# A change to a kernel

A Trainium2 kernel in Tile. Each change is traced through the code before it is run; then its result is given, and at the end why.

## The inputs

From the reference program:

~~~python
D_MODEL = 1024
BATCH = 1
SEQ = 512
DEPTH = 1
DEC_BATCH = 8
DEC_SEQ = 8
PAST_LEN = 1024
PAGE_SIZE = 128
CHUNK = 128
A_WIDTH = D_MODEL
A_GROUPS = 8
A_GDIM = A_WIDTH // A_GROUPS
N_HEADS = 16
HEAD_DIM = 64
N_KV_HEADS = 4
Q_PER_KV = N_HEADS // N_KV_HEADS
WINDOW = 128
N_BUCKETS = 32
MAX_DISTANCE = 128
D_FF = -(-8 * D_MODEL // (3 * 256)) * 256
DEEPNORM_ALPHA = (2 * DEPTH) ** 0.25
DEEPNORM_BETA = (8 * DEPTH) ** -0.25
LN_EPS = 1e-5
NEG_INF = -1e30
O_U = 0
O_V = O_U + A_WIDTH
O_Q = O_V + A_WIDTH
O_K = O_Q + N_HEADS * HEAD_DIM
O_VV = O_K + N_KV_HEADS * HEAD_DIM
O_G = O_VV + N_KV_HEADS * HEAD_DIM
IN_WIDTH = O_G + 2 * D_MODEL
kernel_name = "hybrid_gmlp_swa_sink_decoder_step"
_drawn_inputs = setup_inputs
def setup_inputs(seed: int = 0) -> dict:
    key = jax.random.key(seed)
    ks = jax.random.split(key, 24)
    f32 = jnp.float32
    nrm = lambda k, shp, sc: jax.random.normal(k, shp, f32) * sc
    return {
        "x_prompt": nrm(ks[0], (BATCH, SEQ, D_MODEL), 1.0),
        "x_sample": nrm(ks[1], (DEC_BATCH, DEC_SEQ, D_MODEL), 1.0),
        "cache_swa_k": nrm(ks[2], (DEPTH, DEC_BATCH, WINDOW, N_KV_HEADS, HEAD_DIM), 1.0),
        "cache_swa_v": nrm(ks[3], (DEPTH, DEC_BATCH, WINDOW, N_KV_HEADS, HEAD_DIM), 1.0),
        "rel_bias": nrm(ks[4], (N_BUCKETS, N_HEADS), 0.5),
        "w_in": nrm(ks[5], (DEPTH, D_MODEL, IN_WIDTH), D_MODEL ** -0.5),
        "ln_v_g": 1.0 + nrm(ks[6], (DEPTH, A_WIDTH), 0.05),
        "ln_v_b": nrm(ks[7], (DEPTH, A_WIDTH), 0.02),
        "w_s": nrm(ks[8], (DEPTH, A_GROUPS, CHUNK, CHUNK), CHUNK ** -0.5),
        "b_s": 1.0 + nrm(ks[9], (DEPTH, A_GROUPS, CHUNK), 0.1),
        "sinks": nrm(ks[10], (DEPTH, N_HEADS), 0.5),
        "w_pa": nrm(ks[11], (DEPTH, A_WIDTH, D_MODEL), A_WIDTH ** -0.5),
        "w_pb": nrm(ks[12], (DEPTH, N_HEADS * HEAD_DIM, D_MODEL), (N_HEADS * HEAD_DIM) ** -0.5),
        "w_o": nrm(ks[13], (DEPTH, D_MODEL, D_MODEL), DEEPNORM_BETA * D_MODEL ** -0.5),
        "ln1_g": 1.0 + nrm(ks[14], (DEPTH, D_MODEL), 0.05),
        "ln1_b": nrm(ks[15], (DEPTH, D_MODEL), 0.02),
        "w_gate": nrm(ks[16], (DEPTH, D_MODEL, D_FF), D_MODEL ** -0.5),
        "w_up": nrm(ks[17], (DEPTH, D_MODEL, D_FF), D_MODEL ** -0.5),
        "w_down": nrm(ks[18], (DEPTH, D_FF, D_MODEL), DEEPNORM_BETA * D_FF ** -0.5),
        "ln2_g": 1.0 + nrm(ks[19], (DEPTH, D_MODEL), 0.05),
        "ln2_b": nrm(ks[20], (DEPTH, D_MODEL), 0.02),
    }
def setup_inputs(seed=0):
    import zlib
    import numpy as np
    out = dict(_drawn_inputs(seed))
    spreads = {}
    factors = {'ln_v_b': 2.873,
     'b_s': 3.162,
     'sinks': 27.002,
     'ln1_b': 2.772,
     'ln2_b': 2.951,
     'rel_bias': 3.268}
    for name, (base, spread) in spreads.items():
        noise = np.random.default_rng([zlib.crc32(name.encode()), seed]).standard_normal(out[name].shape)
        drawn = base * np.exp(spread * noise) if base else spread * noise
        out[name] = __import__('jax').numpy.asarray(drawn.astype(out[name].dtype))
    for name, factor in factors.items():
        out[name] = (out[name] * factor).astype(out[name].dtype)
    return out
~~~

## The kernel

This version passes the check below. Parts that the changes do not touch are left out, as marked.

~~~python
import math
from contextlib import ExitStack
import numpy as np
import concourse.bacc as bacc
import concourse.bass as bass
import concourse.tile as tile
from concourse import mybir
from concourse.bass_utils import run_bass_kernel_spmd
F32 = mybir.dt.float32
F32R = mybir.dt.float32r
I32 = mybir.dt.int32
AF = mybir.ActivationFunctionType
ALU = mybir.AluOpType
AX = mybir.AxisListType
P = 128
D = 1024
KC = D // P
NP = 512
NS = 64
NT = NP + NS
HB = NT // 2
NB = NP // P
H = 16
HD = 64
G = 4
DB = 8
DS = 8
W = 128
SK = W + DS
DFF = 2816
FC = DFF // P
# ... lines 32 to 34 left out
NBKT = 32
# ... lines 36 to 38 left out
    half = NBKT // 2
# ... lines 40 to 52 left out
    col = W + np.arange(DS * SK)
# ... lines 54 to 58 left out
HALVES = ((0, 0, HB), (1, HB, NT))
EARLY = ((0, 0, 2 * P), (1, 2 * P, NT))
class Builder:
    def __init__(self, ctx, tc, I, O):
        self.tc, self.nc, self.I, self.O = tc, tc.nc, I, O
        pool = lambda name, bufs, **k: ctx.enter_context(tc.tile_pool(name=name, bufs=bufs, **k))
        self.pk = pool("pk", 1)
        self.px = pool("px", 1)
        self.pc = pool("pc", 22)
        self.pr = pool("pr", 5)
        self.ps_ = pool("psg", 4)
        self.pt = pool("pt", 2)
        self.praw = pool("praw", 3)
        self.phi = pool("phi", 4)
        self.plo = pool("plo", 4)
# ... lines 74 to 79 stand in the diff
        return self.pr.tile([P] + shape, dt, tag="r", name=name)
    def SG(self, name):
        return self.ps_.tile([P, NT], F32, tag="sg", name=name)
    def PS(self, name):
        return self.pp.tile([P, 2, 512], F32, tag="ps", name=name)
    def bank(self, name):
        return self.pb.tile([P, 512], F32, tag="b", name=name)
    def ST(self, n, name):
        return self.pst.tile([P, n], F32, tag=name, name=name)
    def split(self, hi, lo, src):
        self.nc.scalar.copy(out=hi, in_=src)
        return self.nc.vector.tensor_tensor(out=lo, in0=src, in1=hi.bitcast(F32), op=ALU.subtract)
    def fetch(self, n, parts=1):
        while len(self.raws) <= min(n, self.I["wall"].shape[0] - 1):
            i = len(self.raws)
            raw = self.praw.tile([P, 1024], F32, tag="raw", name=f"raw{i}")
            for w in range(parts):
                s = slice(w * 1024 // parts, (w + 1) * 1024 // parts)
                self.nc.sync.dma_start(out=raw[:, s], in_=self.I["wall"][i][:, s])
            self.raws.append(raw)
    def convert(self, n, parts=1, roomy=()):
        while len(self.pieces) <= min(n, self.I["wall"].shape[0] - 1):
            i = len(self.pieces)
            self.fetch(i + 2)
            if i in roomy:
                hi, lo = (self.C([1024], F32R, f"{x}{i}") for x in ("hi", "lo"))
            else:
                hi = self.phi.tile([P, 1024], F32R, tag="hi", name=f"hi{i}")
                lo = self.plo.tile([P, 1024], F32R, tag="lo", name=f"lo{i}")
            for w in range(parts):
                s = slice(w * 1024 // parts, (w + 1) * 1024 // parts)
                self.last_split = self.split(hi[:, s], lo[:, s], self.raws[i][:, s])
            self.pieces.append((hi, lo))
    def unit(self, a, parts=1, ahead=1):
        n = self.unit_no
        self.unit_no += 1
        self.convert(n + ahead, parts)
        f = lambda t: t.rearrange("p (a b) -> p a b", a=a)
        return tuple(f(t) for t in self.pieces[n])
    def weight_group(self):
# ... lines 120 to 130 stand in the diff
            k = len(ops)
            hi = self.phi.tile([P, 1024], F32R, tag="hi", name=f"ghi{n}_{k}")
            lo = self.plo.tile([P, 1024], F32R, tag="lo", name=f"glo{n}_{k}")
            self.last_split = self.split(hi[:, :w], lo[:, :w], src[:, :w])
            for i, x in enumerate(names):
                ops[x] = tuple(q(y, i).rearrange("p (c m) -> p c m", c=4) for y in (hi, lo))
        sub = lambda e, out, x, y: e.tensor_tensor(out=out, in0=x, in1=y, op=ALU.subtract)
        def sums():
# ... lines 139 to 153 stand in the diff
            xh, xl = act(c)
            on = {} if first else {"skip_group_check": True}
            self.mm(out, wh[:, c], xh, first and c == 0, False, **on)
            self.mm(out, wh[:, c], xl, False, False, **on)
            self.mm(out, wl[:, c], xh, False, last and c == 3, **on)
    def mm(self, out, l, r, start, stop, **more):
        self.last_mm = self.nc.tensor.matmul(out, l, r, start=start, stop=stop, **more)
    def fm(self, ps, u, act, blocks=HALVES, ks=range(KC)):
        wh, wl = u
        for k in ks:
            xh, xl = act(k)
            for w, xs in ((wh, (xh, xl)), (wl, (xh,))):
                for b, t0, t1 in blocks:
                    for i, x in enumerate(xs):
                        self.mm(
                            (ps[b] if isinstance(ps, list) else ps[:, b])[:, : t1 - t0], w[:, k, :], x[:, t0:t1],
                            k == 0 and w is wh and i == 0, k == KC - 1 and w is wl,
                        )
    def tm(self, out, act, wh, wl, t, first, last):
        xh, xl, xs = act
        if t < NB:
            s = slice(t * P, (t + 1) * P)
            self.mm(out, xh[:, s], wh, first, False)
            self.mm(out, xh[:, s], wl, False, False)
            self.mm(out, xl[:, s], wh, False, last)
        else:
            self.mm(out, xs, wh, first, False)
            self.mm(out, xs, wl, False, last)
# ... lines 182 to 184 left out
    def stats(self, st, z, n, half):
        if half == 0:
            st = self.pst.tile([P, 12], F32, tag="lnst", name="lnst", bufs=6)
        self.nc.vector.bn_stats(
            out=st[:n, 6 * half : 6 * half + 6], in_=z[:n, 512 * half : 512 * half + 512])
        return st
    def layer_norm(self, st, z, n, g, b):
        nc = self.nc
        mv = self.ST(2, "lnmv")
        r = self.ST(1, "lnr")
        nc.vector.bn_aggr(out=mv[:n], in_=st[:n].rearrange("p (a b) -> p a b", a=2))
        self.rstd(mv, r, n)
        nc.vector.scalar_tensor_tensor(
            out=z[:n], in0=z[:n], scalar=mv[:n, 0:1], in1=g[:n], op0=ALU.subtract, op1=ALU.mult)
        nc.vector.scalar_tensor_tensor(
            out=z[:n], in0=z[:n], scalar=r[:n], in1=b[:n], op0=ALU.mult, op1=ALU.add)
    def bcast(self, dst, src):
        self.nc.sync.dma_start(out=dst, in_=src.to_broadcast([P, src.shape[-1]]))
    def build(self):
        psum = lambda name, bufs: self.tc.tile_pool(
            name=name, bufs=bufs, space=bass.MemoryType.PSUM, reuse_waits="tile")
# ... lines 206 to 217 stand in the diff
        nc = self.nc
        self.ident = self.pk.tile([P, P], F32, name="ident")
        ones = self.SG("ones")
        nc.gpsimd.memset(ones[:, :P], 1.0)
        nc.vector.memset(ones[:, P : P + 1], 1.0)
        nc.scalar.copy(out=ones[:, P + 1 : P + 2], in_=ones[:, P : P + 1])
        nc.gpsimd.affine_select(
            out=self.ident[:], in_=ones[:, :P], pattern=[[1, P]], compare_op=ALU.is_equal,
# ... lines 226 to 231 left out
        ps = self.bank("warm")
        for _ in range(10):
            self.mm(ps, z[:, :P], z[:], True, True)
    def load_x(self):
        nc, xT = self.nc, self.I["xT"]
# ... lines 237 to 239 left out
        self.fetch(0, parts=2)
# ... lines 241 to 247 left out
    def xact(self, k):
        return self.X[:, k, :NT], self.X[:, k, NT:]
# ... lines 250 to 301 left out
        nc.scalar.copy(out=self.kraw[:, c, :], in_=ps[:, 1, HB - 192 : HB])
# ... lines 303 to 322 left out
    def values(self, between):
# ... lines 324 to 328 left out
        for t in range(NB + 1):
# ... lines 330 to 344 left out
            else:
                nc.scalar.copy(out=vout[:NS, 256:512], in_=o[NS:])
                nc.vector.tensor_tensor(
                    out=self.avS[:NS], in0=o[:NS], in1=vout[:NS, 256:512], op=ALU.add)
                self.new_rows("swa_v_sample", self.avS)
    def new_rows(self, name, rows):
        o = self.O[name]
        for b in range(DB):
            self.nc.sync.dma_start(out=o[b, W - DS :], in_=rows[DS * b : DS * b + DS])
# ... lines 354 to 365 stand in the diff
        nc = self.nc
        q0 = n * P
        sc = self.PS(f"sc{g}_{n}")
        for r in range(4):
            q = self.qs[2 * g + r // 2][:, r % 2, q0 : q0 + P]
            s = slice(q0 - P if n else 0, q0 + P if n else 2 * P)
            o = sc[:, r // 2, 256 * (r % 2) : 256 * (r % 2) + 256]
            self.mm(o, q, self.kt[g][:, 0, s], True, False)
            self.mm(o, q, self.kt[g][:, 1, s], False, True)
# ... lines 375 to 387 left out
        st = self.ST(16, "att")
        nm, rs, es, rec = (st[:, 4 * i : 4 * i + 4] for i in range(4))
        nc.vector.tensor_reduce(out=nm, in_=sel, axis=AX.X, op=ALU.max, negate=True)
        sg = self.sinks[:, 4 * g : 4 * g + 4]
# ... lines 392 to 405 left out
        po = self.bank(f"pT{g}_{n}")
# ... lines 407 to 409 left out
        pt = self.R([2, 512], F32R, f"pt{g}_{n}")
# ... lines 411 to 423 left out
        po = self.bank(f"po{g}_{n}")
# ... lines 425 to 429 left out
        nc.scalar.copy(out=bot[:HD, :512], in_=po[HD:])
# ... lines 431 to 451 left out
    def sample_scores(self, kc):
        nc = self.nc
        S = self.C([DB, SK], F32, "samS")
# ... lines 455 to 466 left out
        st = self.ST(32, "satt")
# ... lines 468 to 474 left out
        nc.scalar.activation(out=es, in_=nm, func=AF.Exp, bias=self.sink_p[:, 0:1])
        nc.vector.tensor_tensor(out=rs, in0=rs, in1=es, op=ALU.add)
        nc.vector.reciprocal(out=rec, in_=rs)
        nc.vector.tensor_tensor(
            out=S[:], in0=S[:], in1=rec.unsqueeze(2).to_broadcast([P, DB, SK]), op=ALU.mult)
        return S
    def sample_turn(self, S):
        nc = self.nc
        f32c = lambda s, n: self.C(s, F32, n)
# ... lines 484 to 505 stand in the diff
            for b in range(DB):
                self.mm(o[:, b], vc[b // 4][:, b % 4, HD * g : HD * g + HD], pT[:, b, 32 * g : 32 * g + 32],
                        False, b == DB - 1)
        for g, o in enumerate(outs):
            for r in range(4):
                i = r % 2
                dst = self.yB[g][HD * i : HD * i + HD, r // 2, NP:].rearrange("p (b t) -> p b t", b=DB)
                src = o.rearrange("p b (r t) -> p b r t", r=4)[:, :, r]
# ... lines 514 to 517 left out
    def projections_and_attention(self):
        nc = self.nc
        self.X = self.px.tile([P, KC, 2 * NT], F32R, tag="x", name="X")
        self.XS = self.C([KC, P], F32R, "XS")
        misc = self.misc = self.C([1152], F32, "misc")
        self.kraw = misc[:, :384].rearrange("p (c t) -> p c t", c=2)
        self.Z = self.C([G, 4, 32], F32, "Z")
        self.kt, self.qs, self.u, self.T = [], {}, [], []
# ... lines 526 to 529 left out
        tiles = [self.PS(f"ps0_{c}") for c in range(2)]
# ... lines 531 to 553 left out
        self.yB = []
# ... lines 555 to 560 left out
        for i, (g, n) in enumerate(blocks):
# ... lines 562 to 573 left out
            waiting = g, n, turned
# ... lines 575 to 582 left out
        S, vc = self.sample
        turned = self.sample_turn(S)
        self.sample_rest = lambda: self.sample_values(vc, *turned)
    def run(self, gen):
        for _ in gen:
            pass
    def column_tile(self, kind, c):
        ps = self.PS(f"ps{kind}{c}")
        u = self.unit(KC)
        self.fm(ps, u, self.xact, ks=range(7))
        yield
        self.fm(ps, u, self.xact, ks=range(7, KC))
# ... lines 595 to 604 left out
    def small_tables(self):
        nc, misc = self.nc, self.misc
        self.cmask = misc[:, 384:512].bitcast(I32)
        one = self.SG("one")
# ... lines 609 to 617 left out
        self.bcast(self.sinks, self.I["sinks"])
        nc.sync.dma_start(out=self.sink_p[:, 0:1], in_=self.I["sinks_p"])
        nc.gpsimd.tensor_scalar_mul(self.nsinks, self.sinks, -1.0)
        nc.gpsimd.tensor_scalar_mul(self.sink_p[:, 1:2], self.sink_p[:, 0:1], -1.0)
        m = one[:, 256:264]
        nc.gpsimd.affine_select(
            out=m, in_=one[:, :DB], pattern=[[-DS, DB]], compare_op=ALU.is_ge, fill=0.0, base=0,
            channel_multiplier=1)
# ... lines 626 to 637 stand in the diff
        lnb = self.C([D], F32, "lnvb")
        self.bcast(lng[:], self.I["ln_v_g"])
        self.bcast(lnb[:], self.I["ln_v_b"])
        ws = self.C([8, P], F32, "ws")
        nc.sync.dma_start(out=ws[:], in_=self.I["wsT"])
        nc.gpsimd.affine_select(
            out=ws[:], in_=ws[:], pattern=[[0, 8], [1, P]], compare_op=ALU.is_ge, fill=0.0, base=0,
# ... lines 645 to 651 stand in the diff
                out=wd[DS * b : DS * b + DS, :, DS * b : DS * b + DS], in_=self.I["wsT"][:DS, :, :DS])
        nc.gpsimd.affine_select(
            out=wd[:NS], in_=wd[:NS], pattern=[[0, 8], [1, NS]], compare_op=ALU.is_ge, fill=0.0, base=0,
# ... lines 655 to 753 stand in the diff
        nc.scalar.copy(out=t[:, :NT], in_=src[:])
        nc.vector.tensor_tensor(
            out=t[:, NT + NS :], in0=src[:, :NP], in1=t[:, :NP].bitcast(F32), op=ALU.subtract)
        nc.vector.tensor_tensor(
            out=t[:, NT : NT + NS], in0=src[:, NP:], in1=t[:, NP:NT].bitcast(F32), op=ALU.subtract)
        return t
    def tmact(self, t):
        return t[:, :NP], t[:, NT + NS :], t[:, NP : NP + 2 * NS]
    def residual(self, t, z, acc, s):
        nc = self.nc
        if t < NB:
            return nc.vector.scalar_tensor_tensor(
                out=z[:, s], in0=z[:, s], scalar=ALPHA, in1=acc, op0=ALU.mult, op1=ALU.add)
        else:
            low = self.SG("low")
            nc.scalar.copy(out=low[:NS, :512], in_=acc[NS:])
            nc.vector.scalar_tensor_tensor(
                out=z[:NS, s], in0=z[:NS, s], scalar=ALPHA, in1=low[:NS, :512], op0=ALU.mult, op1=ALU.add)
            return nc.vector.tensor_tensor(out=z[:NS, s], in0=z[:NS, s], in1=acc[:NS], op=ALU.add)
    def output_projection(self):
        nc = self.nc
        lng = self.C([D], F32, "ln1g")
        lnb = self.C([D], F32, "ln1b")
# ... lines 777 to 782 left out
        self.x1T = self.px.tile([P, KC, 2 * NT], F32R, tag="x", name="x1T")
        self.x1raw = [[self.C([4 * HB], F32, f"x1raw{a}{c}") for c in range(2)] for a in range(2)]
        acc = self.accumulators("o0")
        for n in range(4):
            wh, wl = self.unit(2, ahead=int(n < 3))
            for t in range(NB + 1):
                for i in range(2):
                    k = 2 * n + i
                    self.tm(acc[t], self.tmact(self.m[k]), wh[:, i], wl[:, i], t, k == 0, k == KC - 1)
        st = [None] * (NB + 1)
        rows = [P] * NB + [NS]
        for t in range(NB + 1):
            self.residual(t, z[t], acc[t], slice(0, 512))
            st[t] = self.stats(None, z[t], rows[t], 0)
        n = self.unit_no
        self.convert(n + 6, roomy=range(n, n + 4))
        us = [self.unit(2) for _ in range(4)]
# ... lines 800 to 807 stand in the diff
            for c in range(2):
                src = pt[c][:, : 4 * n].rearrange("p (k t) -> p k t", k=4)
                for a in range(2):
                    t0, t1 = max(t * P, a * HB), min(t * P + n, a * HB + HB)
                    if t0 < t1:
                        nc.scalar.copy(
                            out=self.x1raw[a][c].rearrange("p (k t) -> p k t", k=4)[:, :, t0 - a * HB : t1 - a * HB],
                            in_=src[:, :, t0 - t * P : t1 - t * P])
                hi = self.x1T[:, 4 * c : 4 * c + 4, t * P : t * P + n]
                lo = self.x1T[:, 4 * c : 4 * c + 4, NT + t * P : NT + t * P + n]
# ... lines 818 to 828 stand in the diff
                    self.layer_norm(st[n], z[n], rows[n], lng, lnb)
            if i in (2, 3):
                turn(order[i - 2])
        self.turn = turn
        self.x1 = z
    def ffn(self):
        nc = self.nc
        x1T = self.x1T
        act = lambda k: (x1T[:, k, :NT], x1T[:, k, NT:])
        self.h = []
        self.hraw = [self.C([2, NT], F32, "hraw0")]
        us = [self.unit(KC, ahead=0) for _ in range(4)]
        ps = [[self.bank(f"ffn0_{i}_{b}") for b in range(2)] for i in range(4)]
        spare = [p[1] for p in ps]
        turns = [(2, (spare[0], spare[3])), (NB, (spare[1][:, :256], spare[1][:, 256:])),
                 (3, (spare[0], spare[2]))]
        for i in range(4):
            self.fm(ps[i], us[i], act, blocks=EARLY[:1])
            if i < 3:
                self.turn(*turns[i])
        for i in range(4):
            self.fm(ps[i], us[i], act, blocks=EARLY[1:])
            if i % 2:
                sg = self.SG(f"silu{i // 2}")
                for b, t0, t1 in EARLY:
                    s = slice(t0, t1)
# ... lines 855 to 875 stand in the diff
        tt = lambda e, out, x, y, op: e.tensor_tensor(out=out, in0=x, in1=y, op=op)
        tt(nc.vector, a22, a21, a22, ALU.add)
        tt(nc.gpsimd, a21, a11, a21, ALU.subtract)
        tt(nc.vector, a11, a22, a11, ALU.subtract)
        tt(nc.vector, a12, a12, a11, ALU.subtract)
        out = []
        for i, src in ((0, a22), (1, a11), (3, a12), (2, a21)):
            hi, lo = (self.C([4, HB], F32R, f"S{i}{x}") for x in "hl")
            f = lambda t: t.rearrange("p c t -> p (c t)")
# ... lines 885 to 935 stand in the diff
            self.h.append(self.stacked(self.hraw[j // 2][:, j % 2], f"h{j}"))
    def ffn_down(self):
        nc = self.nc
        lng = self.px.tile([P, 2, D], F32, tag="x", name="ln2")
        self.bcast(lng[:, 0], self.I["ln2_g"])
        self.bcast(lng[:, 1], self.I["ln2_b"])
        nu = FC // 2
        banks = lambda name, n: [self.bank(f"{name}_{i}") for i in range(n)]
# ... lines 944 to 956 stand in the diff
            self.residual(t, self.x1[t], acc[t], slice(0, 512))
            st[t] = self.stats(None, self.x1[t], rows[t], 0)
        *acc, spare = banks("d1", NB + 2)
        t3 = [acc[NB - 1][:, :256], spare[:, :256]]
        last = 4
        for n in range(nu - last):
            wh, wl = self.unit(2)
# ... lines 964 to 973 left out
        us = [self.unit(2) for _ in range(last)]
        def rest(t, out, c):
            for k in range(2 * (nu - last), FC):
                wh, wl = us[k // 2 - (nu - last)]
                self.tm(out, self.tmact(self.h[k]), wh[:, k % 2, c], wl[:, k % 2, c], t,
                        False, k == FC - 1)
# ... lines 980 to 1018 left out
def _weights(w_in, w_pa, w_pb, w_o, w_gate, w_up, w_down):
    units = []
    def fm(w):
        units.append(w.reshape(KC, P, P).transpose(1, 0, 2).reshape(P, 1024))
    def pair(w1, w2):
        b = [w.reshape(2, KC // 2, P, P).transpose(0, 2, 1, 3).reshape(2, P, 512) for w in (w1, w2)]
        units.append(np.concatenate([b[0][0], b[1][0]], 1))
        units.append(np.concatenate([b[1][1], b[0][1]], 1))
    def tm(w):
        n = w.shape[1]
        a = 1024 // n
        w = w.reshape(-1, a, P, n).transpose(0, 2, 1, 3)
        units.extend(w.reshape(-1, P, 1024))
    o_v, o_q, o_k, o_av, o_g = 1024, 2048, 3072, 3328, 3584
    col = lambda o, c: w_in[:, o + P * c : o + P * c + P]
    tm(np.concatenate([col(o_k, 0), col(o_q, 0)], 1))
    fm(col(o_q, 1))
    tm(w_in[:, o_av:o_g])
    fm(col(o_q, 2))
    start = {"q": o_q, "k": o_k, "u": 0, "g": o_g}
    for kind, c in FILLS:
# ... lines 1040 to 1052 stand in the diff
        g, u = (w[:, P * j : P * j + P] for w in (w_gate, w_up))
        if j < 2:
            fm(g)
            fm(u)
        else:
            pair(g, u)
    for i in range(2):
        tm(w_down[:, 512 * i : 512 * i + 512])
# ... lines 1061 to 1095 left out
    I = {
        n: nc.dram_tensor(f"in_{n}_dram", v.shape, mybir.dt.from_np(v.dtype), kind="ExternalInput").ap()
        for n, v in arrays.items()
    }
    O = {
        n: nc.dram_tensor(f"out_{n}_dram", s, F32, kind="ExternalOutput").ap()
        for n, (s, _) in _OUTS.items()
    }
# ... lines 1104 to 1111 left out
~~~

## The check

Each version is built for the chip and then run in the instruction-level simulator with its race detector on. The run must end, and the outputs must be finite and agree with the reference within bounds. A version can fail by a data race, a semaphore race, a deadlock, NaN or inf, wrong values, a read of memory that it has not written, or a refusal by the build. The simulator fills memory that was never written with NaN and refuses most reads of bytes that still belong to an earlier tile. Tile gives a tile its slot at its first write; tiles of one tag take their slots in the order in which the code first writes them, while other ready work may be reordered; a deadlock over slots is found when the kernel is built.

## Change 1, to the kernel above

~~~diff
--- before.py
+++ after.py
@@ -74,6 +74,7 @@
         self.pst = pool("pst", 4)
         self.pd = pool("pd", 1, space=bass.MemoryType.DRAM)
         self.unit_no, self.raws, self.pieces = 0, [], []
+        self.rest, self.todo, self.spots = None, [], ()
     def C(self, shape, dt, name):
         return self.pc.tile([P] + shape, dt, tag="c", name=name)
     def R(self, shape, dt, name):
@@ -120,11 +121,11 @@
         nc = self.nc
         n = self.unit_no
         self.unit_no += 2
-        self.fetch(n + 2)
+        self.fetch(n + 1)
         q = lambda t, i: t[:, 512 * i : 512 * i + 512]
         a, b = self.raws[n], self.raws[n + 1]
         self.pieces += [None, None]
-        t = self.pt.tile([P, 1536], F32, tag="t", name=f"t{n}")
+        t = self.pt.tile([P, 1024], F32, tag="t", name=f"t{n}")
         ops = {}
         def parts(src, *names):
             w = 512 * len(names)
@@ -139,15 +140,74 @@
             sub(nc.vector, q(t, 0), q(b, 0), q(a, 1))
             sub(nc.vector, q(a, 1), q(a, 1), q(a, 0))
             sub(nc.gpsimd, q(t, 1), q(b, 0), q(a, 1))
-            sub(nc.gpsimd, q(t, 2), q(b, 1), q(t, 1))
-        return {
-            "ops": ops,
-            "sums": sums,
-            "1": lambda: (parts(a, "B11", "T1"), self.fetch(n + 3)),
-            "2": lambda: parts(t, "T3", "T2"),
-            "3": lambda: (parts(b, "B22", "B21"), self.fetch(n + 4)),
-            "4": lambda: parts(t[:, 1024:], "T4"),
+        def step1():
+            parts(a, "B11", "T1")
+            self.fetch(n + 2)
+        def step3():
+            parts(b, "B22", "B21")
+            sub(nc.gpsimd, q(b, 1), q(b, 1), q(t, 1))
+        def step4():
+            parts(b[:, 512:], "T4")
+            self.fetch(n + 5)
+        return {"ops": ops, "sums": sums, "1": step1, "2": lambda: parts(t, "T3", "T2"), "3": step3, "4": step4}
+    def units_ahead(self):
+        one = lambda: self.convert(len(self.pieces))
+        return {"sums": lambda: None, "1": one, "2": one, "3": one}
+    def first_pair(self):
+        self.w = self.weight_group()
+        for x in ("sums", "1", "2", "3"):
+            self.w[x]()
+    def spare(self, spot):
+        if spot in self.spots and self.todo:
+            self.todo.pop(0)()
+    def pair(self, name, left, g, u, first, final, more):
+        nc = self.nc
+        x, y, z = (self.bank(f"{n}{name}")[:, :HB] for n in "xyz")
+        lo, hi = slice(0, HB), slice(HB, NT)
+        w, rest = self.w, self.rest
+        nxt = self.weight_group() if more else self.units_ahead()
+        go = lambda out, n, first=True: self.product(out, w["ops"][n], left[n], first, True)
+        add = lambda t, s, ps: nc.vector.tensor_tensor(out=t[:, s], in0=ps, in1=t[:, s], op=ALU.add)
+        nxt["sums"]()
+        go(x, "B11")
+        nc.scalar.copy(out=g[:, lo], in_=x)
+        self.spare(0)
+        go(z, "T1")
+        nc.scalar.copy(out=u[:, hi], in_=z)
+        nxt["1"]()
+        if rest:
+            rest()
+        w["4"]()
+        self.spare(2)
+        go(x, "T2", False)
+        nc.scalar.copy(out=u[:, lo], in_=x)
+        self.spare(3)
+        go(z, "B22", False)
+        add(u, lo, z)
+        go(y, "B21")
+        add(g, lo, y)
+        first()
+        nxt["3"]()
+        go(x, "T3", False)
+        add(u, hi, x)
+        nxt["2"]()
+        def finish():
+            go(x, "T4", False)
+            final(x)
+        self.rest, self.w = finish, nxt
+    def end_pairs(self):
+        self.rest()
+        self.rest = None
+    @staticmethod
+    def left(x, S):
+        out = {
+            "B11": lambda c: (x[:, c, :HB], x[:, c, NT : NT + HB]),
+            "B21": lambda c: (x[:, 4 + c, :HB], x[:, 4 + c, NT : NT + HB]),
+            "T4": lambda c: (x[:, 4 + c, HB:NT], x[:, 4 + c, NT + HB :]),
         }
+        for n, (hi, lo) in zip(("T1", "T2", "T3", "B22"), S):
+            out[n] = lambda c, hi=hi, lo=lo: (hi[:, c], lo[:, c])
+        return out
     def product(self, out, w, act, first, last):
         wh, wl = w
         for c in range(4):
@@ -206,12 +266,11 @@
         with psum("pp0", 3) as self.pp, psum("pb0", 2) as self.pb:
             self.constants()
             self.projections_and_attention()
-        with psum("pp", 4) as self.pp:
+        with psum("pb", 8) as self.pb:
             self.sample_first()
             self.gmlp()
             self.merge()
             self.output_projection()
-        with psum("pb", 8) as self.pb:
             self.ffn()
             self.ffn_down()
     def constants(self):
@@ -354,12 +413,12 @@
     def key_outputs(self):
         nc = self.nc
         kout = self.SG("kout")
-        ps = self.PS("pskout")
+        ps = self.bank("pskout")
         for c in range(2):
-            nc.tensor.transpose(ps[:, 0, P * c : P * c + P], self.kraw[:, c, :P], self.ident[:])
-            nc.tensor.transpose(ps[:NS, 0, 256 + P * c : 256 + P * c + P], self.kraw[:, c, P:], self.ident[:])
-        nc.scalar.copy(out=kout[:, :256], in_=ps[:, 0, :256])
-        nc.scalar.copy(out=kout[:NS, 256:512], in_=ps[:NS, 0, 256:512])
+            nc.tensor.transpose(ps[:, P * c : P * c + P], self.kraw[:, c, :P], self.ident[:])
+            nc.tensor.transpose(ps[:NS, 256 + P * c : 256 + P * c + P], self.kraw[:, c, P:], self.ident[:])
+        nc.scalar.copy(out=kout[:, :256], in_=ps[:, :256])
+        nc.scalar.copy(out=kout[:NS, 256:512], in_=ps[:NS, 256:512])
         nc.sync.dma_start(out=self.O["swa_k_prompt"], in_=kout[:, :256])
         self.new_rows("swa_k_sample", kout[:, 256:512])
     def attention_scores(self, g, n):
@@ -484,22 +543,23 @@
         pnew = self.SG("pnew")
         nc.vector.tensor_copy(
             out=pnew[:, :NS].rearrange("p (b j) -> p b j", b=DB), in_=S[:, :, W:])
-        ps = self.PS("pst")
-        for b in range(DB):
-            nc.tensor.transpose(ps[:, b // 4, P * (b % 4) : P * (b % 4) + P], S[:, b, :W], self.ident[:])
         pT = f32c([DB, P], "spT")
-        self.turned = nc.scalar.copy(out=pT.rearrange("p (c b) q -> p c (b q)", c=2), in_=ps[:])
-        ps2 = self.PS("pst2")
-        nc.tensor.transpose(ps2[:NS, 0, :P], pnew[:, :NS], self.ident[:])
+        for c in range(2):
+            ps = self.bank(f"pst{c}")
+            for b in range(4):
+                nc.tensor.transpose(ps[:, P * b : P * b + P], S[:, 4 * c + b, :W], self.ident[:])
+            self.turned = nc.scalar.copy(out=pT[:, 4 * c : 4 * c + 4].rearrange("p b q -> p (b q)"), in_=ps)
+        ps2 = self.bank("pst2")
+        nc.tensor.transpose(ps2[:NS, :P], pnew[:, :NS], self.ident[:])
         pN = f32c([DB, P], "spN")
         nc.vector.tensor_tensor(
-            out=pN[:NS], in0=ps2[:NS, 0, :P].unsqueeze(1).to_broadcast([NS, DB, P]),
+            out=pN[:NS], in0=ps2[:NS, :P].unsqueeze(1).to_broadcast([NS, DB, P]),
             in1=self.bmask[:NS].unsqueeze(2).to_broadcast([NS, DB, P]), op=ALU.mult)
         return pT, pN
     def sample_values(self, vc, pT, pN):
         nc = self.nc
-        po = self.PS("pso")
-        outs = [po[:HD, g // 2, 256 * (g % 2) : 256 * (g % 2) + 256].rearrange("p (b q) -> p b q", b=DB)
+        po = [self.bank(f"pso{c}") for c in range(2)]
+        outs = [po[g // 2][:HD, 256 * (g % 2) : 256 * (g % 2) + 256].rearrange("p (b q) -> p b q", b=DB)
                 for g in range(G)]
         for g, o in enumerate(outs):
             self.mm(o, self.avS[:NS, HD * g : HD * g + HD], pN[:NS, :, 32 * g : 32 * g + 32], True, False)
@@ -626,12 +686,6 @@
         nc.gpsimd.affine_select(
             out=self.bmask, in_=m, pattern=[[DS, DB]], compare_op=ALU.is_ge, fill=0.0, base=DS - 1,
             channel_multiplier=-1)
-    def gate(self, ps, j):
-        if j % 2 == 0:
-            self.T.append(self.C([2, NT], F32, f"T{j}"))
-        return self.nc.scalar.activation(
-            out=self.T[j // 2][:, j % 2].rearrange("p (b c) -> p b c", b=2), in_=ps[:, :, :HB],
-            func=AF.Sigmoid)
     def gmlp(self):
         nc = self.nc
         lng = self.C([D], F32, "lnvg")
@@ -645,7 +699,7 @@
             channel_multiplier=-1)
         bs = self.C([8, P], F32, "bs")
         self.bcast(bs.rearrange("p g t -> p (g t)"), self.I["b_s"])
-        wd = self.C([8, NS], F32, "wd")
+        wd = self.pk.tile([P, 8, NS], F32, name="wd")
         nc.gpsimd.memset(wd[:NS], 0.0)
         for b in range(DB):
             nc.sync.dma_start(
@@ -655,99 +709,150 @@
             channel_multiplier=-1)
         v = [self.R([D], F32, f"v{t}") for t in range(NB + 1)]
         st = [None] * (NB + 1)
-        for half in range(2):
+        rows = [P] * NB + [NS]
+        def tile(t, out, u, ks):
+            for k in ks:
+                wh, wl = u[k // 2]
+                self.tm(out, (*self.xact(k), self.XS[:, k, :]), wh[:, k % 2], wl[:, k % 2], t, k == 0, k == KC - 1)
+        def evacuate(t, acc, half):
             s = slice(512 * half, 512 * half + 512)
-            acc = self.accumulators(f"v{half}")
-            for n in range(4):
-                wh, wl = self.unit(2)
-                for t in range(NB + 1):
-                    for i in range(2):
-                        k = 2 * n + i
-                        self.tm(acc[t], (*self.xact(k), self.XS[:, k, :]), wh[:, i], wl[:, i], t, k == 0, k == KC - 1)
-                if n == 0 and half == 0:
-                    self.sample_rest()
-            for t in range(NB):
-                nc.scalar.activation(out=v[t][:, s], in_=acc[t], func=AF.Gelu_apprx_tanh)
-                st[t] = self.stats(st[t], v[t], P, half)
-            low = self.SG(f"vlow{half}")
-            nc.scalar.copy(out=low[:NS, :512], in_=acc[NB][NS:])
-            nc.vector.tensor_tensor(out=low[:NS, :512], in0=acc[NB][:NS], in1=low[:NS, :512], op=ALU.add)
-            nc.scalar.activation(out=v[NB][:NS, s], in_=low[:NS, :512], func=AF.Gelu_apprx_tanh)
-            st[NB] = self.stats(st[NB], v[NB], NS, half)
+            if t < NB:
+                nc.scalar.activation(out=v[t][:, s], in_=acc, func=AF.Gelu_apprx_tanh)
+            else:
+                low = self.SG(f"vlow{half}")
+                nc.scalar.copy(out=low[:NS, :512], in_=acc[NS:])
+                nc.vector.tensor_tensor(out=low[:NS, :512], in0=acc[:NS], in1=low[:NS, :512], op=ALU.add)
+                nc.scalar.activation(out=v[t][:NS, s], in_=low[:NS, :512], func=AF.Gelu_apprx_tanh)
+            st[t] = self.stats(st[t], v[t], rows[t], half)
+        norm = lambda t: self.layer_norm(st[t], v[t], rows[t], lng, lnb)
+        acc = self.accumulators("v0")
+        for n in range(4):
+            u = {n: self.unit(2)}
+            for t in range(NB + 1):
+                tile(t, acc[t], u, (2 * n, 2 * n + 1))
+            if n == 0:
+                self.sample_rest()
+            if n == 1:
+                self.input_sums()
+        for t in range(NB + 1):
+            evacuate(t, acc[t], 0)
         with self.tc.issue_after(self.turned.ins):
             for t in self.u:
                 nc.scalar.activation(out=t[:], in_=t[:], func=AF.Gelu_apprx_tanh)
-        for t in range(NB + 1):
-            n = P if t < NB else NS
-            self.layer_norm(st[t], v[t], n, lng, lnb)
-        nc.sync.dma_start(out=self.O["gmlp_v_sample"], in_=v[NB][:NS])
+        us = [self.unit(2, ahead=int(n < 3)) for n in range(4)]
+        for t in range(3):
+            acc = self.bank(f"acc_v1_{t}")
+            tile(t, acc, us, range(KC))
+            evacuate(t, acc, 1)
+            norm(t)
+        acc = [self.bank(f"acc_v1_{t}") for t in (3, NB)]
+        for k in range(KC):
+            for t in (3, NB):
+                tile(t, acc[t - 3], us, (k,))
+        for t in (3, NB):
+            evacuate(t, acc[t - 3], 1)
         self.v, self.ws, self.wd, self.bs = v, ws, wd, bs
+        self.todo = [lambda: norm(3), lambda: norm(NB)]
+    def input_sums(self):
+        nc = self.nc
+        S = [[self.C([4, HB], F32R, f"X{n}{i}") for i in "hl"] for n in ("S1", "S2", "S4")]
+        tt = lambda e, out, x, y, op: e.tensor_tensor(out=out, in0=x, in1=y, op=op)
+        for c in range(4):
+            p, q = self.SG(f"xr{c}"), self.SG(f"xr{c + 4}")
+            nc.sync.dma_start(out=p[:], in_=self.I["xT"][:, c])
+            nc.sync.dma_start(out=q[:], in_=self.I["xT"][:, c + 4])
+            a11, a21, a12, a22 = p[:, :HB], p[:, HB:], q[:, :HB], q[:, HB:]
+            tt(nc.gpsimd, a22, a21, a22, ALU.add)
+            tt(nc.vector, a11, a22, a11, ALU.subtract)
+            tt(nc.vector, a12, a12, a11, ALU.subtract)
+            for (hi, lo), a in zip(S, (a22, a11, a12)):
+                self.split(hi[:, c], lo[:, c], a)
+        self.XSums = S
+    def input_sum3(self):
+        nc = self.nc
+        hi, lo = self.X[:, :4, HB:NT], self.X[:, :4, NT + HB :]
+        for c in range(4):
+            p = self.SG(f"xs{c}")
+            nc.sync.dma_start(out=p[:], in_=self.I["xT"][:, c])
+            nc.gpsimd.tensor_tensor(out=p[:, HB:], in0=p[:, :HB], in1=p[:, HB:], op=ALU.subtract)
+            self.split(hi[:, c], lo[:, c], p[:, HB:])
+        return hi, lo
     def accumulators(self, name):
-        t = [self.PS(f"acc_{name}_{i}") for i in range(3)]
-        return [t[i // 2][:, i % 2, :] for i in range(NB + 1)]
+        return [self.bank(f"acc_{name}_{i}") for i in range(NB + 1)]
     def spatial_gate(self, g):
         nc = self.nc
         cs = slice(P * g, P * g + P)
-        ps = self.PS(f"sgu{g}")
+        ps, pn = (self.bank(f"sgu{g}_{i}") for i in range(2))
         for c in range(NB):
-            self.mm(ps[:, 0, P * c : P * c + P], self.v[c][:, cs], self.ws[:, g], True, True)
-        self.mm(ps[:, 1, :NS], self.v[NB][:NS, cs], self.wd[:NS, g], True, True)
+            self.mm(ps[:, P * c : P * c + P], self.v[c][:, cs], self.ws[:, g], True, True)
+        self.mm(pn[:, :NS], self.v[NB][:NS, cs], self.wd[:NS, g], True, True)
         y = self.SG(f"ya{g}")
         f = lambda a: a.rearrange("p (c t) -> p c t", c=NB)
         nc.vector.tensor_tensor(
-            out=f(y[:, :NP]), in0=f(ps[:, 0]), in1=self.bs[:, g].unsqueeze(1).to_broadcast([P, NB, P]),
+            out=f(y[:, :NP]), in0=f(ps), in1=self.bs[:, g].unsqueeze(1).to_broadcast([P, NB, P]),
             op=ALU.add)
         f = lambda a: a.rearrange("p (b t) -> p b t", b=DB)
         nc.vector.tensor_tensor(
-            out=f(y[:, NP:]), in0=f(ps[:, 1, :NS]),
+            out=f(y[:, NP:]), in0=f(pn[:, :NS]),
             in1=self.bs[:, g, :DS].unsqueeze(1).to_broadcast([P, DB, DS]), op=ALU.add)
-        nc.vector.tensor_tensor(out=y[:], in0=y[:], in1=self.u[g // 2][:, g % 2], op=ALU.mult)
-        t = self.C([2, NT], F32R, f"yA{g}")
-        self.split(t[:, 0], t[:, 1], y[:])
-        return t
+        u = self.u[g // 2][:, g % 2]
+        nc.vector.tensor_tensor(out=u, in0=y[:], in1=u, op=ALU.mult)
     def merge(self):
         nc = self.nc
-        half = lambda a: a.rearrange("p (b c) -> p b c", b=2)
-        def gate(j, name, sg):
-            ps = self.PS(f"ps{name}{j}")
-            self.fm(ps, self.unit(KC), self.xact)
-            return nc.scalar.activation(out=half(sg), in_=ps[:, :, :HB], func=AF.Sigmoid)
+        for t in self.T:
+            nc.scalar.activation(out=t[:], in_=t[:], func=AF.Sigmoid)
+        left = self.left(self.X, (*self.XSums[:2], self.input_sum3(), self.XSums[2]))
+        self.first_pair()
+        T = [self.T[0][:, i] for i in range(2)]
+        gB = []
+        yA, yB = [], []
+        def part(dst, src, pool, name):
+            t = pool([2, NT], F32R, name)
+            self.split(t[:, 0], t[:, 1], src)
+            dst.append(t)
+        def gates(i, g, u, more):
+            def final(x):
+                self.copied = nc.scalar.activation(out=g[:, HB:], in_=x, func=AF.Sigmoid)
+                nc.scalar.activation(out=u[:], in_=u[:], func=AF.Sigmoid)
+            first = lambda: nc.scalar.activation(out=g[:, :HB], in_=g[:, :HB], func=AF.Sigmoid)
+            self.pair(f"g{i}", left, g, u, first, final, more)
+        self.todo += [self.key_outputs] + [lambda g=g: self.spatial_gate(g) for g in range(8)]
+        self.todo += [lambda g=g: part(yA, self.u[g // 2][:, g % 2], self.R, f"yA{g}") for g in range(4)]
+        self.spots = (2, 3)
+        with self.tc.manual_schedule():
+            for i in range(7):
+                if i in (3, 4):
+                    g, u = (self.SG(f"gb{i}_{k}") for k in range(2))
+                else:
+                    t = self.C([2, NT], F32, f"T{i}")
+                    g, u = t[:, 0], t[:, 1]
+                (T if i < 3 else gB).extend((g, u))
+                gates(i, g, u, i < 6)
+        for w in self.todo:
+            w()
+        self.todo, self.spots = [], ()
+        self.end_pairs()
+        for g in range(len(yA), 8):
+            part(yA, self.u[g // 2][:, g % 2], self.C, f"yA{g}")
         def product(j, name, y):
-            ps = self.PS(f"ps{name}{j}")
+            ps = [self.bank(f"ps{name}{j}_{b}") for b in range(2)]
             self.fm(ps, self.unit(KC), lambda k: (y[k][:, 0], y[k][:, 1]))
             return ps
-        yA = []
-        for t in self.T:
-            nc.scalar.activation(out=t[:], in_=t[:], func=AF.Sigmoid)
-        for j in range(2, 8):
-            ps = self.PS(f"psga{j}")
-            self.fm(ps, self.unit(KC), self.xact)
-            copied = self.gate(ps, j)
-            if j == 2:
-                self.key_outputs()
-            for g in range(len(yA), min(8, max(0, 3 * j - 10))):
-                yA.append(self.spatial_gate(g))
-        T = [t[:, i] for t in self.T for i in range(2)]
+        def times(ps, x, out):
+            for b, t0, t1 in HALVES:
+                nc.vector.tensor_tensor(out=out[:, t0:t1], in0=ps[b][:, :HB], in1=x[:, t0:t1], op=ALU.mult)
         for j in range(8):
-            ps = product(j, "pa", yA)
-            with self.tc.issue_after(self.last_split.ins):
-                nc.vector.tensor_tensor(out=half(T[j]), in0=ps[:, :, :HB], in1=half(T[j]), op=ALU.mult)
-        with self.tc.issue_after(copied.ins):
+            times(product(j, "pa", yA), T[j], T[j])
+        with self.tc.issue_after(self.copied.ins):
             for n, src in (("swa_k_sample", "cache_k"), ("swa_v_sample", "cache_v")):
                 nc.scalar.dma_start(out=self.O[n][:, : W - DS], in_=self.I[src][:, DS:])
-        yB = []
         for j in range(8):
-            t = self.C([2, NT], F32R, f"yBs{j}")
-            self.split(t[:, 0], t[:, 1], self.yB[j // 2][:, j % 2])
-            yB.append(t)
+            part(yB, self.yB[j // 2][:, j % 2], self.C, f"yBs{j}")
         self.m = []
         for j in range(8):
-            sg = self.SG(f"gb{j}")
-            gate(j, "gb", sg[:])
-            ps = product(j, "pb", yB)
-            nc.vector.tensor_tensor(out=half(sg[:]), in0=ps[:, :, :HB], in1=half(sg[:]), op=ALU.mult)
-            nc.gpsimd.tensor_tensor(out=sg[:], in0=sg[:], in1=T[j], op=ALU.add)
-            self.m.append(self.stacked(sg, f"m{j}"))
+            times(product(j, "pb", yB), gB[j], gB[j])
+            nc.gpsimd.tensor_tensor(out=gB[j][:], in0=gB[j][:], in1=T[j], op=ALU.add)
+            self.m.append(self.stacked(gB[j], f"m{j}"))
     def stacked(self, src, name):
         nc = self.nc
         t = self.C([2 * NT], F32R, name)
@@ -800,8 +905,7 @@
         def turn(t, pt=None):
             n = rows[t]
             if pt is None:
-                pt = self.PS(f"x1t{t}")
-                pt = pt[:, 0], pt[:, 1]
+                pt = [self.bank(f"x1t{t}_{c}") for c in range(2)]
             for k in range(KC):
                 nc.tensor.transpose(
                     pt[k // 4][:, n * (k % 4) : n * (k % 4) + n], z[t][:n, P * k : P * k + P], self.ident[:n, :n])
@@ -818,11 +922,11 @@
                 self.split(hi, lo, src)
         order = (0, 1, 2, NB, 3)
         for i, t in enumerate(order):
-            ps = self.PS(f"acc_o1_{t}")
+            ps = self.bank(f"acc_o1_{t}")
             for k in range(KC):
                 wh, wl = us[k // 2]
-                self.tm(ps[:, 0], self.tmact(self.m[k]), wh[:, k % 2], wl[:, k % 2], t, k == 0, k == KC - 1)
-            summed = self.residual(t, z[t], ps[:, 0], slice(512, 1024))
+                self.tm(ps, self.tmact(self.m[k]), wh[:, k % 2], wl[:, k % 2], t, k == 0, k == KC - 1)
+            summed = self.residual(t, z[t], ps, slice(512, 1024))
             self.stats(st[t], z[t], rows[t], 1)
             for n in order[max(0, i - 1) : i] + (order[4:] if i == 4 else ()):
                 with self.tc.issue_after(summed.ins):
@@ -855,21 +959,14 @@
                     nc.scalar.activation(out=sg[:, s], in_=ps[i - 1][b][:, : t1 - t0], func=AF.Silu)
                     nc.vector.tensor_tensor(
                         out=self.hraw[0][:, i // 2, s], in0=ps[i][b][:, : t1 - t0], in1=sg[:, s], op=ALU.mult)
-        S = self.combinations()
-        left = {
-            "B11": lambda c: (x1T[:, c, :HB], x1T[:, c, NT : NT + HB]),
-            "B21": lambda c: (x1T[:, 4 + c, :HB], x1T[:, 4 + c, NT : NT + HB]),
-            "T4": lambda c: (x1T[:, 4 + c, HB:NT], x1T[:, 4 + c, NT + HB :]),
-        }
-        for x, (hi, lo) in zip(("T1", "T2", "T3", "B22"), S):
-            left[x] = lambda c, hi=hi, lo=lo: (hi[:, c], lo[:, c])
-        w = self.weight_group()
-        for x in ("sums", "1", "2", "3"):
-            w[x]()
-        self.rest = None
+        left = self.left(x1T, self.combinations())
+        self.first_pair()
+        self.spots = (3,)
         with self.tc.manual_schedule():
             for j in range(2, FC):
-                w = self.ffn_group(j, w, left, j + 1 == FC)
+                if j >= FC - 3:
+                    self.todo.append(lambda n=j - FC + 4: self.stack_h(n))
+                self.ffn_pair(j, left)
     def combinations(self):
         nc = self.nc
         (a11, a12), (a21, a22) = self.x1raw
@@ -885,51 +982,17 @@
             self.split(f(hi), f(lo), src)
             out.append((i, (hi, lo)))
         return [x for _, x in sorted(out, key=lambda o: o[0])]
-    def ffn_group(self, j, w, left, last):
-        nc = self.nc
-        x, y, z = (self.bank(f"{n}{j}")[:, :HB] for n in "xyz")
+    def ffn_pair(self, j, left):
+        nc = self.nc
         g, u = self.SG(f"g{j}"), self.SG(f"u{j}")
-        lo, hi = slice(0, HB), slice(HB, NT)
-        nxt = None if last else self.weight_group()
-        prepare = (lambda k: None) if last else (lambda k: nxt[k]())
-        ops = w["ops"]
-        go = lambda out, n, first=True: self.product(out, ops[n], left[n], first, True)
-        add = lambda t, s, ps: nc.vector.tensor_tensor(out=t[:, s], in0=ps, in1=t[:, s], op=ALU.add)
+        if j % 2 == 0:
+            self.hraw.append(self.C([2, NT], F32, f"hraw{j}"))
+        h = self.hraw[-1][:, j % 2]
         silu = lambda s, src: nc.scalar.activation(out=g[:, s], in_=src, func=AF.Silu)
-        rest = self.rest
-        prepare("sums")
-        go(x, "B11")
-        nc.scalar.copy(out=g[:, lo], in_=x)
-        go(z, "T1")
-        nc.scalar.copy(out=u[:, hi], in_=z)
-        prepare("1")
-        if rest:
-            rest()
-        w["4"]()
-        go(x, "T2", False)
-        nc.scalar.copy(out=u[:, lo], in_=x)
-        go(z, "B22", False)
-        add(u, lo, z)
-        go(y, "B21")
-        add(g, lo, y)
-        silu(lo, g[:, lo])
-        prepare("3")
-        go(x, "T3", False)
-        add(u, hi, x)
-        prepare("2")
-        if j % 2 == 0:
-            if j + 2 < FC:
-                self.hraw.append(self.C([2, NT], F32, f"hraw{j}"))
-            else:
-                t = self.pt.tile([P, 1536], F32, tag="t", name=f"hraw{j}")
-                self.hraw.append(t[:, : 2 * NT].rearrange("p (a b) -> p a b", a=2))
-        h = self.hraw[-1][:, j % 2]
-        def finish():
-            go(x, "T4", False)
-            silu(hi, x)
+        def final(x):
+            silu(slice(HB, NT), x)
             nc.vector.tensor_tensor(out=h, in0=u[:], in1=g[:], op=ALU.mult)
-        self.rest = finish
-        return nxt
+        self.pair(f"f{j}", left, g, u, lambda: silu(slice(0, HB), g[:, :HB]), final, j + 1 < FC)
     def stack_h(self, n):
         while len(self.h) < min(n, FC):
             j = len(self.h)
@@ -944,13 +1007,13 @@
         acc = banks("d0", NB + 1)
         for n in range(nu):
             wh, wl = self.unit(2)
-            self.stack_h(2 * n + 6)
+            self.stack_h(2 * n + 4)
             for t in range(NB + 1):
                 for i in range(2):
                     k = 2 * n + i
                     self.tm(acc[t], self.tmact(self.h[k]), wh[:, i], wl[:, i], t, k == 0, k == FC - 1)
             if n == 0:
-                self.rest()
+                self.end_pairs()
         st = [None] * (NB + 1)
         rows = [P] * NB + [NS]
         for t in range(NB + 1):
@@ -1040,13 +1103,11 @@
         fm(col(start[kind], c))
     for i in range(2):
         tm(w_in[:, o_v + 512 * i : o_v + 512 * i + 512])
-    for j in range(2, 8):
-        fm(col(o_g, j))
-    for j in range(8):
-        fm(w_pa[:, P * j : P * j + P])
-    for j in range(8):
-        fm(col(o_g + D, j))
-        fm(w_pb[:, P * j : P * j + P])
+    for j in range(2, 16, 2):
+        pair(col(o_g, j), col(o_g, j + 1))
+    for w in (w_pa, w_pb):
+        for j in range(8):
+            fm(w[:, P * j : P * j + P])
     for i in range(2):
         tm(w_o[:, 512 * i : 512 * i + 512])
     for j in range(FC):
~~~

### Trace

1. Hunks in order.
- Builder fields `rest`, `todo` and `spots` are added.
- `weight_group`: tile `t` (tag "t") shrinks from 1536 to 1024 columns. T4 is now made in place in raw `b`, and the fetches move.
- `units_ahead`, `first_pair`, `spare`, `pair`, `end_pairs` and `left` are new. They touch tags raw, t, hi, lo and b.
- PSUM: one pool "pb" of 8 banks now serves everything after attention.
- `key_outputs`, `sample_turn` and `sample_values` use single banks.
- `gate` is removed and `wd` moves to pool pk.
- `gmlp` is reordered, with `input_sums` and `input_sum3` (tags c and sg).
- `spatial_gate` writes `u` in place.
- `merge` computes gates in pairs. Tags are c, r, sg and b.
- `output_projection` uses banks. The ffn goes through `pair`, and `stack_h` moves.
- Weight packing becomes pairs of gate columns, then w_pa, then w_pb.

2. Is T4 still the same value? `pair` packs a = [B11, B12] and b = [B22, B21]. `sums` gives t0 = B22-B12 (T3), a1 = B12-B11 (T1) and t1 = B22-T1 (T2). Previously t2 = q(b,1)-q(t,1). Now `sub(nc.gpsimd, q(b, 1), q(b, 1), q(t, 1))` runs after `parts(b, "B22", "B21")` has read B21, so it is B21-T2 as before. All operands are SBUF, which GpSimd may access. The write after read on `b` is tracked. The value holds.

3. Do the gate weights match the units consumed? `range(2, 16, 2)` gives 7 pairs, which is 14 units, for columns 2..15. The pair loop runs i = 0..6. T starts with two gates from attention and takes six from i = 0..2, making 8. gB takes eight from i = 3..6. Next come w_pa (8 units) and w_pb (8 units), in the order of the two product loops. The counts agree.

4. Raw slots: there are 3. With w at n-2 and nxt at n, nxt step 1 holds raw n-1 (its T4 pending) and n+1, and releases n after `parts(a, ...)`. Then `fetch(n + 2)` makes three. w step 4 frees n-1 and fetches n+3, which is again three. This closes for middle trips if a released slot is taken from the free pool.
On the last gate pair, call the first group's unit N. Raws N+13, N+14 and N+15 are live when `units_ahead` "1" calls `convert(N+14)`. That calls `fetch(N+16)` before the split of N+14 and before w step 4 frees N+13, so four are wanted in trace order. The readers are on ScalarE and VectorE and do not depend on N+16. Whether `manual_schedule` accepts this is not settled by any printed line, so it remains a possible slot stall.

5. hi/lo slots: there are 4. At nxt step 1 the live ones are the previous T4, w3, w2 and nxt1, which is four. `rest()` frees the previous T4, then w4 is allocated. B22 and B21 free w3 before nxt3, and T3 frees w2 before nxt2. This fits.

6. PSUM: the v0 phase holds five accumulators while `sample_rest` takes two `pso` banks, making 7 of 8. In `gates`, x, y and z of one pair plus x held for `finish` leave room for `pskout` or the two `sgu` banks. The accumulating T2 and B22 products land on x and z after their copies, with bits set by the first product. No bank shortage shows.

7. Space: pt falls by 2·2048 = 4096 bytes and pk gains 8·64·4 = 2048. pr may grow from 4096 to 4608 per slot, 5·512 = 2560. The net is at most +512 bytes. Several pk tiles stand in lines left out, so the total cannot be formed.

8. Tag "sg": is its pool large enough for gates kept there? `self.ps_ = pool("psg", 4)` gives four slots, unchanged. The loop has `if i in (3, 4): g, u = (self.SG(f"gb{i}_{k}") for k in range(2))`. These four tiles become gB[0..3]. Their last uses are `times(product(j, "pb", yB), gB[j], gB[j])`, the add with T[j] and `self.stacked(gB[j], ...)`, all in the final loop of `merge`.

9. What else takes "sg" in that window? `spatial_gate` does: `y = self.SG(f"ya{g}")`. So does `key_outputs`, with `kout`. The queue `todo` starts with norm(3) and norm(NB), then `key_outputs`, spatial gates 0..7 and four parts. `spots = (2, 3)`, so `spare(0)` pops nothing and each pair pops two.
- Pair 0: norm(3), norm(NB).
- Pair 1: key_outputs, gate 0.
- Pair 2: gates 1, 2.
- Pair 3: gates 3, 4. gb3_0 and gb3_1 hold two slots, and ya3 and ya4 take the other two and release them.
- Pair 4: gates 5, 6.
- Pair 5: gate 7, part 0.
- Pair 6: parts 1, 2.

10. Pair 4 by hand. `nc.scalar.copy(out=g[:, lo], in_=x)` first writes gb4_0. `nc.scalar.copy(out=u[:, hi], in_=z)` first writes gb4_1. Slots held: gb3_0, gb3_1, gb4_0 and gb4_1, four of four. Then `self.spare(2)` runs gate 5, and its first VectorE add writes ya5, a fifth live tile of tag "sg".

11. Can any of the four be released without ya5? gB[0] is released after the m0 split, which needs the add with T[0]. T[0] there is the output of `times(product(j, "pa", yA), T[j], T[j])`. That product reads all eight `y[k]`, and yA[5] is the split of `self.u[2][:, 1]`, written by `tensor_tensor(out=u, in0=y[:], in1=u)` from ya5. So ya5 waits for gB[0], which waits for ya5.
Could ya5 be written before gb4_0 or gb4_1? First writes of one tag keep code order, and both gb4 writes precede it. Reordering of other ready work gives no escape. The cycle is closed.

12. Could something stop the build earlier? The step 4 stall comes later, at pair 6, and is the same class. The ffn keeps g and u in "sg" for one pair each, and `stack_h` is limited to spot 3; neither is reached.

13. Weighing: the "sg" exhaustion at gate pair 4 holds on every schedule and surfaces when slots are assigned. The raw order at pair 6 is only possible, and space is the remaining doubt. The forecast is a slot deadlock found at build.

Verdict before the run: it deadlocks (chance of passing: 4 in 100).

### Result

The version deadlocked.

~~~text
DeadlockException: Deadlock detected!
Tile ya5_3537 (needed by I-3538, InstTensorTensor from kernel.py::791) is waiting for a slot of tag 'sg' of pool 'psg' (bufs=4); all of that tag's slots are held by gb3_0_3324, gb3_1_3325, gb4_0_3469, gb4_1_3470.
Tile raw44_3652 (needed by I-3653, InstDMACopy from kernel.py::99) is waiting for a slot of tag 'raw' of pool 'praw' (bufs=3); all of that tag's slots are held by raw41_3383, raw42_3508, raw43_3528.
Tile zg5_3617 (needed by I-3635, InstMatmult from kernel.py::220) is waiting for a slot of tag 'b' of pool 'pb' (bufs=8); all of that tag's slots are held by sgu5_0_3530, sgu5_1_3531, sgu6_0_3554, sgu6_1_3555, xg4_3471, xg5_3615, yg4_3472, zg4_3473.
If the tiles on a line above must be live at the same time, raise bufs= for their tag or give some of them another tag.
  line 1170, in kernel: nc = program(arrays)
  line 1165, in program: with tile.TileContext(nc) as tc, ExitStack() as ctx:
~~~

## Trying a fix

Steps 9 to 11: ya5 waits on gb3_0, gb3_1, gb4_0, gb4_1 in `psg`; raw44 and zg5 stall behind it. `spots` skips spot 0, so gates 5 to 7 follow gb4. Likewise h0..h20, `hraw20` and h21 need 23 of 22 tag "c" slots.

~~~diff
--- before.py
+++ after.py
@@ -819,5 +819,5 @@
         self.todo += [self.key_outputs] + [lambda g=g: self.spatial_gate(g) for g in range(8)]
         self.todo += [lambda g=g: part(yA, self.u[g // 2][:, g % 2], self.R, f"yA{g}") for g in range(4)]
-        self.spots = (2, 3)
+        self.spots = (0, 2, 3)
         with self.tc.manual_schedule():
             for i in range(7):
@@ -986,7 +986,11 @@
         nc = self.nc
         g, u = self.SG(f"g{j}"), self.SG(f"u{j}")
-        if j % 2 == 0:
-            self.hraw.append(self.C([2, NT], F32, f"hraw{j}"))
-        h = self.hraw[-1][:, j % 2]
+        if j >= FC - 2:
+            self.hraw.append(u)
+            h = u[:]
+        else:
+            if j % 2 == 0:
+                self.hraw.append(self.C([2, NT], F32, f"hraw{j}"))
+            h = self.hraw[-1][:, j % 2]
         silu = lambda s, src: nc.scalar.activation(out=g[:, s], in_=src, func=AF.Silu)
         def final(x):
@@ -997,5 +1001,6 @@
         while len(self.h) < min(n, FC):
             j = len(self.h)
-            self.h.append(self.stacked(self.hraw[j // 2][:, j % 2], f"h{j}"))
+            src = self.hraw[j // 2][:, j % 2] if j < FC - 2 else self.hraw[j - FC // 2 + 1]
+            self.h.append(self.stacked(src, f"h{j}"))
     def ffn_down(self):
         nc = self.nc
~~~

Three pops a pair put gates 6 and 7 in pair 3, so ya7 is written before gb4_0 and the four gb tiles fill "sg" alone. The last two products stay in `u`, so h21 takes slot 22 of "c"; pair 21 holds four "sg" tiles and `rest()` needs no fifth. Raw46 can wait while raw44 is split. Left-out tiles of "c", space and values of the new sums remain doubtful. Chance of passing: 72 in 100.

The patched version produced NaN or inf.

~~~text
output 0 (1, 512, 1024): relative error 7.311e-07 (under 2e-2 is asked for); farthest at (0, 86, 283): 0.09463592618703842 for 0.0946398377418518
output 1 (8, 8, 1024): relative error 7.166e-07 (under 2e-2 is asked for); farthest at (3, 2, 559): 2.838440179824829 for 2.8384439945220947
output 2 (1, 1, 128, 4, 64): relative error 5.855e-07 (under 2e-2 is asked for); farthest at (0, 0, 15, 2, 46): 2.2075693607330322 for 2.2075648307800293
output 3 (1, 1, 128, 4, 64): relative error 5.967e-07 (under 2e-2 is asked for); farthest at (0, 0, 76, 0, 11): -2.2791831493377686 for -2.279188394546509
output 4 (1, 8, 128, 4, 64): relative error 1.495e-07 (under 2e-2 is asked for); farthest at (0, 7, 123, 3, 22): 1.9463917016983032 for 1.946387529373169
output 5 (1, 8, 128, 4, 64): relative error 1.469e-07 (under 2e-2 is asked for); farthest at (0, 4, 126, 2, 29): 3.4092559814453125 for 3.4092509746551514
[cut]
~~~

### A second try, on top of the first

The first try's two faults are gone: the version builds, runs and ends. Another fault that the deadlock hid now shows. The message prints outputs 0 to 5, each with a relative error below 1e-6, and is cut there, so the NaN or inf belongs to an output not shown. Change 1 deleted `nc.sync.dma_start(out=self.O["gmlp_v_sample"], in_=v[NB][:NS])` when it rewrote the end of `gmlp`, and no printed line writes that output any more. Its DRAM stays unwritten, and the simulator fills unwritten memory with NaN. The trace's hunk list missed the loss. A repair has to store `v[NB]` after its normalisation. That now runs from `todo`, so the store belongs in the same entry as `norm(NB)`; at the end of `gmlp` it would send unnormalised rows.

~~~diff
--- before.py
+++ after.py
@@ -753,5 +753,8 @@
             evacuate(t, acc[t - 3], 1)
         self.v, self.ws, self.wd, self.bs = v, ws, wd, bs
-        self.todo = [lambda: norm(3), lambda: norm(NB)]
+        def last_rows():
+            norm(NB)
+            nc.sync.dma_start(out=self.O["gmlp_v_sample"], in_=v[NB][:NS])
+        self.todo = [lambda: norm(3), last_rows]
     def input_sums(self):
         nc = self.nc
~~~

The store again reads the 64 normalised rows, as in the passing kernel. It stands at spot 2 of pair 0, after that trip's raw fetches, and for its data waits only for `norm(NB)`, which needs no later fetch, so the sync queue moves on. `v[NB]` keeps its tag "r" slot until the store and spatial gate 7's product have ended, and four parts and later tiles can wait for it. The doubt left is another fault in the cut part of the message. Chance of passing: 95 in 100.

The patched version passed the check.

The last run confirms the restored store and, with the first try's edits, every output within bounds; the patched version was not run on a chip. The patch cures the slot faults by moving spatial gates and parts earlier and keeping the last two products in `u`. It gives up the free spot 0. Keeping the last `hraw` in a wide enough tile of tag "t", as the earlier kernel did, would mend the tag "c" count alone, and only if the wider slots still fit in SBUF beside `wd` in pk and the grown pr; no run tried it. No run tested the `hraw` hunk alone, so its 23-slot count rests on the code.

## Why change 1 failed

The rule comes from the message and the stated slot rules: a first write waits while its tag's slots are all held, and it can never proceed if every holder's last reader needs that write. Before the change, `merge` made `gb{j}` tiles only after all spatial gates were done, one per trip, and the other gate results lived in tag "c".

The second fault follows from another stated rule: the simulator fills memory that was never written with NaN, so an output whose only store is deleted fails even where every computed value is right. Before the change, `gmlp` issued that store right after the layer norms.

By count, the same slot rule also bears on tag "c" in `stack_h`: the 22 `h` tiles fill its 22 slots, and the last `hraw` must outlive the write of h21. The earlier kernel protected this by keeping that `hraw` in pool "pt". No run showed this fault by itself.

On a chip. The build stops while the instructions are being ordered, so no program exists and nothing reaches a chip.

The trace in hindsight. Steps 8 to 11 decided the first fault; they hold.
Step 4's doubt about raw slots is settled: the patched version leaves `weight_group` and `units_ahead` as they were, and it builds and passes. The raw wait in the message was a consequence. Step 12 is wrong to write of that stall as one that comes at pair 6. It is also wrong that the ffn keeps `g` and `u` for one pair each: `finish` reads them after the next pair has first written its own, so four "sg" tiles are live there. Step 7's space doubt is settled too, since the patched version resizes no pool and its build was accepted.
The trace missed that the change drops the `gmlp_v_sample` store. It also stopped at the `merge` deadlock without counting tag "c" in `stack_h`, after step 1 had noted that tile `t` shrinks; the last `hraw` had been kept in a tile of that tag.

To carry over. When a change keeps results in a rotating scratch tag across interleaved work, count at the first write of each temporary of that tag the tiles then held plus that temporary, and check whether the kept tiles' last reader depends on such a temporary. When a rewrite moves work, check that each output's store is still there.
